# A change to a kernel

A Trainium2 kernel in raw Bass. Each change is traced through the code before it is run; then its result is given, and at the end why.

## The inputs

From the reference program:

~~~python
D_MODEL = 1024
BATCH = 1
SEQ = 1024
DEPTH = 2
DEC_BATCH = 8
DEC_SEQ = 4
PAST_LEN = 4096
PAGE_SIZE = 128
N_MIXERS = 2
HEAD_DIM = 64
A_HEADS = 12
A_KV_HEADS = 4
A_GROUP = A_HEADS // A_KV_HEADS
WINDOW = 128
BLOCK = 128
W_BUF = min(WINDOW, PAST_LEN)
B_WIDTH = 768
B_GROUPS = 4
B_GROUP_DIM = B_WIDTH // B_GROUPS
CHUNK = 128
X_HEADS = 4
X_WIDTH = X_HEADS * HEAD_DIM
N_MEM = 256
D_FF = 2816
CONV_W = 3
N_A = (DEPTH + 1) // 2
N_B = DEPTH // 2
A_Q = A_HEADS * HEAD_DIM
A_KV = A_KV_HEADS * HEAD_DIM
A_IN = A_Q + 2 * A_KV + X_WIDTH
A_OUT = A_Q + X_WIDTH
B_IN = 2 * B_WIDTH + X_WIDTH
B_OUT = B_WIDTH + X_WIDTH
EPS = 1e-6
NEG = -1e30
kernel_name = 'swa_sink_gmlp_chunk_memattn_convffn_step'
~~~

The reference program's inputs, by name, type and shape:

~~~text
x_prompt: float32 [1, 1024, 1024]
x_sample: float32 [8, 4, 1024]
cache_win_k: float32 [1, 8, 128, 4, 64]
cache_win_v: float32 [1, 8, 128, 4, 64]
cache_mem_k: float32 [2, 8, 256, 4, 64]
cache_mem_v: float32 [2, 8, 256, 4, 64]
state_conv: float32 [2, 8, 2, 2816]
mem_prompt: float32 [1, 256, 1024]
norm1_g: float32 [2, 1024]
norm2_g: float32 [2, 1024]
mem_norm_g: float32 [2, 1024]
w_in_a: float32 [1, 1024, 1536]
q_norm_a: float32 [1, 64]
k_norm_a: float32 [1, 64]
sinks_a: float32 [1, 12]
w_out_a: float32 [1, 1024, 1024]
w_in_b: float32 [1, 1024, 1792]
v_norm_b: float32 [1, 768]
w_s_b: float32 [1, 4, 128, 128]
b_s_b: float32 [1, 4, 128]
w_out_b: float32 [1, 1024, 1024]
w_mem_kv: float32 [2, 1024, 512]
xq_norm: float32 [2, 64]
xk_norm: float32 [2, 64]
w_ffn_in: float32 [2, 1024, 5632]
conv_w: float32 [2, 3, 2816]
conv_b: float32 [2, 2816]
w_down: float32 [2, 2816, 1024]
~~~

## The kernel

This version passes the check below. Parts that the changes do not touch are left out, as marked.

~~~python
from contextlib import ExitStack
import concourse.bass as bass
from concourse import mybir
F32 = mybir.dt.float32
F32R = mybir.dt.float32r
ACT = mybir.ActivationFunctionType
ALU = mybir.AluOpType
AX = mybir.AxisListType.X
P = 128
D_MODEL = 1024
KD = D_MODEL // P
SEQ = 1024
# ... lines 13 to 15 left out
T = TS + SEQ
# ... lines 17 to 23 left out
D_FF = 2816
NF = D_FF // P
NG = NF // 2
EPS = 1e-6
N_MEMU = 8
IN_A, IN_B, OUT_U = 12, 14, 8
FFN_UNITS = 3 * NF
R_INA = 0
R_OUTA = R_INA + IN_A
R_INB = R_OUTA + OUT_U
R_OUTB = R_INB + IN_B
S_INA = N_MEMU
S_OUTA = S_INA + IN_A
S_FFN = [S_OUTA + OUT_U, 0]
S_INB = S_FFN[0] + FFN_UNITS
S_OUTB = S_INB + IN_B
S_FFN[1] = S_OUTB + OUT_U
N_STREAM = S_FFN[1] + FFN_UNITS
O_OUTA = S_OUTA
O_INB = O_OUTA + OUT_U
# ... lines 44 to 105 left out
HT, HC = T // 2, T // 4
HK = KD // 2
HB = HK * P
NPAIR = 2 * NG
NPROD = 7
GPAIRS = 2
NGRP = (NG - 1) // GPAIRS
# ... lines 113 to 121 left out
SPILL = {"B11": 0, "T4": 1, "B21": 2, "B22": 3, "T1": 4, "T2": 5, "T3": 6}
DBLOCK = ["T2", "B11", "T1", "T3", "B21", "B22", "T4"]
# ... lines 124 to 132 left out
def down_unit(f):
    return 1 + 6 * (f // 2) + (4 if f // 2 < NG - 1 else 3) + f % 2
# ... lines 135 to 143 left out
def hybrid_step(nc, d, o, slopes):
    ctx = ExitStack()
    with ctx:
# ... lines 147 to 178 left out
        conv_c = put("conv_c", [P, 2, NF, 4])
        state_at = cursor[0]
        state_in = put("state_in", [P, NF, 16])
        state_out_at = cursor[0]
        state_out = put("state_out", [P, NF, 18])
# ... lines 184 to 292 left out
        t2_hi = put("t2_hi", [P, HK, HT], F32R)
# ... lines 294 to 300 left out
        t2_lo = put("t2_lo", [P, HK, HT], F32R)
# ... lines 302 to 310 left out
        t2_f = put("t2_f", [P, HK, HT])
# ... lines 312 to 331 left out
        t_buf = put("t_buf", [P, 3, HT])
# ... lines 333 to 356 left out
        rb = put("rb", [P, T])
# ... lines 358 to 371 left out
        proj = sem("chunks_projected")
# ... lines 373 to 423 left out
        silued, c_scaled = sem("silu_done"), sem("silu_scaled")
        st_copied = sem("conv_state_copied")
        halves_scaled, operand_sum = sem("second_halves_scaled"), sem("operand_sums")
        operand_cut, operand_low = sem("operand_high"), sem("operand_low")
        ffn_landed = [sem(f"ffn_raw_landed{s}") for s in range(3)]
        w_summed, w_cut, w_ready = sem("weight_sums"), sem("weight_block_high"), sem("weight_block_low")
        prod = sem("products_done")
        p1_copied, taken = sem("first_product_copied"), sem("pair_parts_taken")
        a_normed, up_scaled, g_summed = sem("conv_input_normed"), sem("up_multiplied"), sem("g_sums")
        spilled = sem("g_spilled")
        g_landed = [sem(f"g_landed{k}") for k in range(NPROD)]
        g_cut, g_ready = sem("g_high"), sem("g_low")
        added, p1_added = sem("down_parts_added"), sem("first_products_added")
        std_done, std_added = sem("last_down_projected"), sem("last_down_added")
        spill = nc.dram_tensor("g_spill", [NG - 1, P, NPROD, HT], F32).ap()
        flat_hi = w_hi[:, :, :].rearrange("p s n -> p (s n)")
        flat_lo = w_lo[:, :, :].rearrange("p s n -> p (s n)")
        flat_sum = w_sum[:, :, :].rearrange("p s n -> p (s n)")
        def block_of(flat, j):
            if j < NPROD * NPAIR:
                return flat[:, HB * (j % 4):HB * (j % 4 + 1)]
# ... lines 445 to 451 stand in the diff
                return block_of(flat_sum, j)
            at = DB * ["S1", "S2", "S4", "S3"].index(name)
            flat = sums_odd if (pair - NPAIR) % 2 == 1 or pair == NPAIR else sums_even
            return flat[:, at:at + DB].rearrange("p (m n) -> p m n", m=GPAIRS)
        def freed_by(j):
            b = j - NPROD * NPAIR
            return j - 4 if b < 0 else NPROD * NPAIR - 4 + b // 2 if b < 8 else j - 8
        def done(l, j):
            return FFN_PROD * l + j + 1
        def raw_unit(v):
            return (raw[:, 0], raw[:, 1], raw2[:, :])[v % 3]
        def raw_turn(l, v):
            in_two = [u for u in range(2 * NPAIR, 2 * NPAIR + DPAIRS) if u % 3 == v % 3]
            return 16 * ((F_UNITS * l + v) // 3 + 1 + len(in_two) * l + len([u for u in in_two if u <= v]))
        def weight_part(name, v):
            if v < 2 * NPAIR:
                n = v // 2
                a, b = raw_unit(2 * n), raw_unit(2 * n + 1)
# ... lines 470 to 473 left out
        def cut_at(l, name, k):
            at = {"B11": 2 * k, "T1": 2 * k + 1, "T2": 8 + k, "B22": 10, "T3": 11, "B21": 12, "T4": 13}[name]
            return 14 * l + at + 1
        def sum_at(l, name, k):
            at = {"T1": k, "T2": 4 + 3 * k, "T3": 5 + 3 * k if k < 3 else 15, "T4": 6 + 3 * k if k < 3 else 14}[name]
            return 16 * l + at + 1
# ... lines 480 to 495 left out
        def _(sp):
# ... lines 497 to 531 left out
            def load_unit(l, v):
# ... lines 533 to 544 left out
                else:
                    src = d["w"][S_FFN[l] + down_unit(2 * NG - 2 + v - 2 * NPAIR - DPAIRS)]
# ... lines 547 to 553 left out
            def store_g(l, i):
                sp.wait_ge(g_summed, 4 * ((NG - 1) * l + i + 1))
                sp.dma_start(spill[i, :, 0:4, :], c_buf[:, :, :].rearrange("p f (h n) -> p (f h) n", h=2)) \
                    .then_inc(spilled, 16)
                sp.dma_start(spill[i, :, 4:7, :], t_buf[:, :, :]).then_inc(spilled, 16)
# ... lines 559 to 563 left out
            def ffn(l):
# ... lines 565 to 577 left out
                sp.wait_ge(spilled, 32 * ((NG - 1) * l + GPAIRS))
# ... lines 579 to 584 left out
                sp.wait_ge(spilled, 32 * (NG - 1) * (l + 1))
                for g in range(NGRP):
                    for q in range(NOP):
                        if g + 1 < NGRP:
                            if q == 0 and g > 0:
                                sp.wait_ge(prod, done(l, NPROD * (NPAIR + NOP * g) - 1))
                            for k in range(2 * q, min(2 * q + 2, NPROD)):
                                if g == 0 and k == NPROD - 1:
                                    sp.wait_ge(up_scaled, 3 * NG * (l + 1))
# ... lines 594 to 600 left out
            sp.wait_ge(proj, 3 * (R_INA + IN_A))
# ... lines 602 to 623 left out
            sp.wait_ge(proj, 3 * (R_INB + IN_B))
# ... lines 625 to 629 left out
            stream(O_OUTB + 2, O_OUTB + OUT_U, S_OUTB - O_OUTB)
            ffn(1)
        @block.gpsimd
        def _(pool):
            def low(slot, n, hi, lo):
                pool.wait_ge(hi_cut, n + 1)
                pool.tensor_tensor(lo, raw[:, slot], hi.bitcast(F32), ALU.subtract).then_inc(prepped, 1)
# ... lines 637 to 646 left out
            def low_pairs(n0, pairs):
                with pool.Fori(0, pairs) as i:
                    for s in range(2):
                        low_up(2 * i + n0 + s, s, s)
            def low_block(l, j, name, v):
                pool.wait_ge(w_cut, done(l, j))
                whole = sum_of(j, name) if name[0] == "S" else weight_part(name, v)
                pool.tensor_tensor(block_of(flat_lo, j), whole, block_of(flat_hi, j).bitcast(F32), ALU.subtract) \
                    .then_inc(w_ready, 1)
            def slot_free(l, j):
                if j < 4:
                    pool.wait_ge(proj, 3 * ((R_OUTA, R_OUTB)[l] + 7 + j // 2))
                else:
                    pool.wait_ge(prod, done(l, freed_by(j)))
            def sum_block(l, pair, j, name, a, b, op, after=None):
                if pair < NPAIR or pair == NPAIR and name in ("S3", "S4"):
                    slot_free(l, j)
                elif pair == NPAIR:
                    pool.wait_ge(taken, 6 * (NPAIR * (l + 1) - 1))
# ... lines 666 to 672 stand in the diff
            def pair_first(l, n):
                j, v = NPROD * n, 2 * n
                low_block(l, j, "A11", v)
                pool.wait_ge(ffn_landed[(v + 1) % 3], raw_turn(l, v + 1))
                sum_block(l, n, j + 1, "S1", weight_part("A21", v), weight_part("A22", v), ALU.add)
            def pair_middle(l, n):
                j, v = NPROD * n, 2 * n
                sum_block(l, n, j + 2, "S2", weight_part("A11", v), block_of(flat_sum, j + 1), ALU.subtract, after="S1")
                pool.wait_ge(w_summed, sums(l, n, "S2"))
                low_block(l, j + 1, "S1", v)
                sum_block(l, n, j + 3, "S4", weight_part("A12", v), block_of(flat_sum, j + 2), ALU.add)
                pool.wait_ge(w_summed, sums(l, n, "S4"))
                low_block(l, j + 2, "S2", v)
                low_block(l, j + 3, "S4", v)
            def pair_last(l, n):
                j, v = NPROD * n, 2 * n
                sum_block(l, n, j + 4, "S3", weight_part("A21", v), weight_part("A11", v), ALU.subtract)
                low_block(l, j + 4, "S3", v)
                low_block(l, j + 5, "A12", v)
                low_block(l, j + 6, "A22", v)
            def down_weights(l, p):
# ... lines 694 to 698 left out
                sum_block(l, pair, j + DPOS["S2"], "S2", weight_part("A11", v), s1_sum, ALU.subtract, after="S1")
                if p > 0:
                    sum_block(l, pair, j + DPOS["S4"], "S4", weight_part("A12", v), s2_sum, ALU.add, after="S2")
                    sum_block(l, pair, j + DPOS["S3"], "S3", weight_part("A21", v), weight_part("A11", v), ALU.subtract)
# ... lines 703 to 705 left out
                if p == 0:
                    sum_block(l, pair, j + DPOS["S3"], "S3", weight_part("A21", v), weight_part("A11", v), ALU.subtract)
# ... lines 708 to 712 left out
            def low_out_and_add(w, l, o_out):
                for oo in range(KD):
                    if oo + 2 < OUT_U:
# ... lines 716 to 767 left out
            for l in range(2):
                m = mx[l]
                pool.wait_ge(proj, 3 * ((R_INA + IN_A) if l == 0 else (R_INB + IN_B)))
# ... lines 771 to 840 left out
        def _(pe):
# ... lines 842 to 857 left out
            def unit(n, r, slot, w=None, early=None, after=None, cut=None, ws=None, inside=None):
                pe.wait_ge(prepped, n + 1)
                for c in range(NCH):
# ... lines 861 to 863 left out
                    if cut is not None:
                        chunk(slot, slot, c, CUT_ORDER[cut][AHEAD if c == 0 else 0:],
                              lambda k: pe.wait_ge(mx[cut]["o_done"], past(cut, "o_done") + KD * c + CUT_ORDER[cut].index(k) + 1),
                              first=c > 0).then_inc(proj, 1)
                    else:
# ... lines 869 to 873 left out
                        chunk(slot, slot if ws is None else ws, c, range(KD), landed).then_inc(proj, 1)
# ... lines 875 to 923 left out
            def front():
                for q, (u, c) in enumerate(FRONT_X):
# ... lines 926 to 931 left out
                    chunk(u, u, c, range(KD), landed).then_inc(proj, 1)
# ... lines 933 to 1130 left out
            def prompt_attention(l):
# ... lines 1132 to 1154 left out
                def first_outputs():
                    pe.wait_ge(prepped, (O_OUTA, O_OUTB)[l] + 1)
                    pe.wait_ge(m["exped"], 2 * M)
                    pe.wait_ge(freed[0], 3 * ((R_OUTA, R_OUTB)[l] // 2))
# ... lines 1159 to 1274 left out
            def gate_up(l):
                w, r0 = 2 * l + 1, (R_OUTA, R_OUTB)[l]
                operands = [(b11_hi, b11_lo), (t1_hi, t1_lo), (t2_hi, t2_lo), (b22_hi, b22_lo), (t3_hi, t3_lo),
                            (b21_hi, b21_lo), (t4_hi, t4_lo)]
                last_part = [("B11", 3), ("T1", 3), ("T2", 1), ("B22", 0), ("T3", 0), ("B21", 0), ("T4", 0)]
                for n in range(NPAIR):
                    before = 6 * (NPAIR * l + n)
                    for pos in range(NPROD):
                        j = NPROD * n + pos
                        if n == 0:
                            pe.wait_ge(operand_low, cut_at(l, *last_part[pos]))
                            if pos == 0:
                                pe.wait_ge(freed[0], 3 * ((r0 + 6) // 2 + 1))
                            if pos == 1:
                                pe.wait_ge(freed[1], 3 * ((r0 + 7) // 2) + 1)
                            if pos == 2:
                                pe.wait_ge(freed[1], 3 * ((r0 + 7) // 2 + 1))
                        elif pos in (0, 2):
                            pe.wait_ge(taken, before - (1 if pos == 0 else 0))
                        if pos in (3, 4):
                            pe.wait_ge(taken, before + pos - 2)
                        if pos == 5:
                            pe.wait_ge(p1_copied, NPAIR * l + n + 1)
                        if pos == 6:
                            pe.wait_ge(taken, before + 4)
                        pe.wait_ge(w_ready, done(l, j))
                        product(CHAIN[pos], j, operands[pos], range(HK), pos in (0, 1, 2), True)
# ... lines 1302 to 1308 stand in the diff
                ends = 6 * NPAIR * (l + 1)
                for p in range(DPAIRS):
                    g = p // NOP
                    before = NPROD * (DPAIRS * l + p)
                    slots = [down_slot(p), 0, 1, down_slot(p), 0, 1, down_slot(p)]
                    for pos in range(NPROD):
                        j = NPROD * (NPAIR + p) + pos
                        if p % NOP == 0:
                            pe.wait_ge(g_ready, NPROD * (NGRP * l + g) + pos + 1)
                        if pos == 0 and p == 0:
                            pe.wait_ge(silued, NF * (l + 1))
                        if pos == 0 and p == 1:
                            pe.wait_ge(taken, ends)
                        if pos == 0 and p >= 2:
                            pe.wait_ge(added, before - NPROD)
                        if pos in (1, 2):
                            if p == 0:
                                pe.wait_ge(taken, ends - (1 if pos == 1 else 3))
                            else:
# ... lines 1328 to 1332 left out
            def last_down(l):
                parts = NPROD * DPAIRS * (l + 1)
                v = 2 * NPAIR + DPAIRS
                pe.wait_ge(up_scaled, 3 * NG * (l + 1))
# ... lines 1337 to 1358 left out
            for l in range(2):
# ... lines 1360 to 1402 left out
                s0, r0 = (O_OUTA, R_OUTA) if l == 0 else (O_OUTB, R_OUTB)
                for s in range(2):
                    unit(s0 + s, r0 // 2, s, cut=l if s == 0 else None)
                with pe.Fori(1, OUT_U // 2) as i:
# ... lines 1407 to 1410 left out
        def _(act):
            def scopy(out, in_):
                return act.activation(out, in_, ACT.Copy)
            def high_of_unit(n, slot, dst, free=None, turn=None):
# ... lines 1415 to 1419 left out
                scopy(dst, raw[:, slot]).then_inc(hi_cut, 1)
            def high_up(n, r):
                high_of_unit(n, n % 2, w_hi[:, r % 2], (proj, 3 * (r - 1)) if r >= 2 else None)
# ... lines 1423 to 1437 left out
            def front_root(beside):
# ... lines 1439 to 1442 left out
                for c in range(NCH):
                    act.wait_ge(spread, c + 1)
                    scopy(rb[:, c * CH:(c + 1) * CH], ps[:, FRONT_RB[c], 0:CH]).then_inc(rb_taken, 1)
            def load_table(function):
                act.activation(cols[:, 7:8], cols[:, 6:7], function)
            def norm_root_of(w, c):
                act.wait_ge(ssq_sum, NCH * (w - 1) + c + 2)
                act.activation(rb[:, c * CH:(c + 1) * CH], ps[:, norm_bank(w, c), 0:CH], ACT.Sqrt, bias=cols[:, 0:1],
# ... lines 1451 to 1462 left out
            def high_front(n):
                free = None
                if n >= 2:
                    kind, q = FRONT[n - 2]
                    free = (proj, 5 if q == 0 else 3 * (q + 1)) if kind == "in" else (mem_proj, q + 1)
# ... lines 1468 to 1476 left out
            scopy(w_hi[:, 0, 0:D_MODEL // 2], raw[:, 0, 0:D_MODEL // 2]).then_inc(first_hi, 1)
            act.wait_ge(gain_landed, 16)
            for e in range(KD * NCH):
                if e == 2:
                    act.wait_ge(raw_landed[0], 16)
                    scopy(w_hi[:, 0, D_MODEL // 2:], raw[:, 0, D_MODEL // 2:]).then_inc(hi_cut, 1)
                if e == KD:
                    act.wait_ge(raw_landed[1], 16)
                    scopy(w_hi[:, 1, 0:D_MODEL // 2], raw[:, 1, 0:D_MODEL // 2]).then_inc(first_hi, 1)
                    scopy(w_hi[:, 1, D_MODEL // 2:], raw[:, 1, D_MODEL // 2:]).then_inc(hi_cut, 1)
# ... lines 1487 to 1520 left out
            def memory_step(u):
# ... lines 1522 to 1526 left out
                if u in (5, 6):
                    l = u - 5
                    act.wait_ge(mem_vt, l + 1)
                    scopy(mem_v[:, l, :, :], ps[:, 7, :].rearrange("p (k f) -> p k f", k=2)).then_inc(mem_vd, 1)
# ... lines 1531 to 1534 left out
            def sample_step(l, step, a=0):
                m = mx[l]
                ss = s_stat if l == 0 else s_stat1
                def spread_batches(at, n, src):
                    dst = sp_pad[:, at:at + n, :].rearrange("p j (c u r) -> p (j c) u r", c=4, u=4)
                    scopy(dst[:, :, 0:4:3, :], src.rearrange("p (q b r) -> p q b r", b=2, r=16)) \
# ... lines 1541 to 1556 left out
                if step == "new turn":
                    act.wait_ge(m["s_turned"], past(l, "s_turned") + 2)
                    scopy(sp_new[:, :, :], ps[0:TS, 7, 0:384].rearrange("p (j n) -> p j n", j=3)) \
# ... lines 1560 to 1564 left out
                if step == "window values":
                    act.wait_ge(m["s_pv"], past(l, "s_pv") + 1)
                    scopy(s_p[:, 0:2, :].rearrange("p j n -> p (j n)"), ps[:, 7, :]).then_inc(m["s_o_taken"], 1)
                if step == "memory values":
                    act.wait_ge(m["s_pv"], past(l, "s_pv") + (2 if l == 0 else 1))
                    if l == 0:
                        scopy(s_p[:, 2:4, :].rearrange("p j n -> p (j n)"), ps[:, 7, :]).then_inc(m["s_o_taken"], 1)
                    else:
                        scopy(s_p[:, 3, :], ps[:, 7, 256:512]).then_inc(m["s_o_taken"], 1)
            def prompt_attention(l):
# ... lines 1575 to 1595 left out
                def take(n):
# ... lines 1597 to 1605 left out
                    scopy(pt[:, n % 2, b0 * P:4 * P].rearrange("p (b r k) -> p r b k", r=2, k=64),
                          ps[:, 4:6, at + 64 * b0:at + 256].rearrange("p r (b k) -> p r b k", k=64)) \
                        .then_inc(m["pturned_taken"], 1)
                def cut(e):
# ... lines 1610 to 1619 left out
                    scopy(h_hi[:, k, cs], z[:, out_tile(l, k), cs]).then_inc(m["o_cut"], 1)
                def take_values(q):
                    act.wait_ge(m["turned"], q + 1 if q < 2 else q + 2)
                    scopy(v_tok[:, 2 * q:2 * q + 2, :].rearrange("p b n -> p (b n)"), ps[:, 4 + q if q < 2 else 7, :]) \
# ... lines 1624 to 1633 left out
                for it in range(0 if l == 1 else 2, M + 2):
# ... lines 1635 to 1639 left out
                    if l == 0 and it == 2:
                        act.wait_ge(m["turned"], 3)
                        scopy(k_tok[:, :], ps[0:TS, 7, 0:256]).then_inc(m["turned_taken"], 1)
                        scopy(v_tok[0:TS, NB, :], ps[0:TS, 7, 256:512]).then_inc(m["turned_taken"], 1)
# ... lines 1644 to 1653 left out
            def high_block(l, j, name, v):
                if j < 4:
                    act.wait_ge(proj, 3 * ((R_OUTA, R_OUTB)[l] + 7 + j // 2))
                else:
                    act.wait_ge(prod, done(l, freed_by(j)))
                if name[0] == "S":
                    pair = j // NPROD
                    act.wait_ge(w_summed, sums(l, pair, name))
                    whole = sum_of(j, name)
                else:
                    u = v + 1 if v < 2 * NPAIR and name == "A22" else v
                    act.wait_ge(ffn_landed[u % 3], raw_turn(l, u))
                    whole = weight_part(name, v)
                scopy(block_of(flat_hi, j), whole).then_inc(w_cut, 1)
            UP_NAMES = ["A11", "S1", "S2", "S4", "S3", "A12", "A22"]
            DOWN_NAMES = ["S2", "A11", "S1", "S3", "A12", "S4", "A22"]
            def high_weights(l, j):
                n, pos = j // NPROD, j % NPROD
                if n < NPAIR:
                    high_block(l, j, UP_NAMES[pos], 2 * n)
                elif n < NPAIR + DPAIRS:
                    high_block(l, j, DOWN_NAMES[pos], 2 * NPAIR + n - NPAIR)
            def operand_gain(l, k):
# ... lines 1677 to 1682 stand in the diff
                    act.activation(t1_hi[:, k, :], t1_f[:, k, :], ACT.Copy, scale=operand_gain(l, k)).then_inc(operand_cut, 1)
                else:
                    act.activation(b22_f[:, k, :], x[:, oo, HT:], ACT.Copy, scale=operand_gain(l, oo)).then_inc(halves_scaled, 1)
            def whole_of(t):
                return t[:, :, :].rearrange("p k n -> p (k n)")
            def high_g(l, g, k):
                act.wait_ge(g_landed[k], 16 * (NGRP * l + g + 1))
                scopy(g_hi[g % 2][k][:, :, :], g_f[g % 2][k][:, :, :]).then_inc(g_cut, 1)
            def tap2(l, i, s):
                f = 2 * i + s
                act.wait_ge(a_normed, NF * l + f + 1)
                cc = conv_c[:, l, f, :]
                if s == 1:
                    act.wait_ge(silued, NF * l + f)
                act.activation(c_prompt, a_buf[:, s, TS:T], ACT.Identity, bias=cc[:, 3:4], scale=cc[:, 2:3])
                act.activation(c_smp[:, s, :].rearrange("p (b t) -> p b t", b=DEC_BATCH),
                               ss_in[:, s, :].rearrange("p (b t) -> p b t", b=DEC_BATCH)[:, :, 2:6], ACT.Identity,
                               bias=cc[:, 3:4], scale=cc[:, 2:3]).then_inc(c0_done, 1)
            def silu(l, i, s):
                act.wait_ge(conv_done, NF * l + 2 * i + s + 1)
                if s == 0:
                    act.wait_ge(spilled, 32 * ((NG - 1) * l + i))
                act.activation(c_buf[:, s, TS:T], c_prompt, ACT.Silu)
                act.activation(c_buf[:, s, 0:TS], c_smp[:, s, :], ACT.Silu).then_inc(silued, 1)
            def copy_first(l, n):
                act.wait_ge(prod, done(l, NPROD * n))
                if n == 1:
                    act.wait_ge(ssq_sum, NCH * (2 * l + 1) + 1)
                if n >= 2:
                    act.wait_ge(taken, 6 * (NPAIR * l + n - 1))
                scopy(halves_of(first_of(n)), chain_banks(0)).then_inc(p1_copied, 1)
# ... lines 1714 to 1721 stand in the diff
                high_weights(l, 3)
                scopy(whole_of(b22_hi), whole_of(b22_f)).then_inc(operand_cut, 1)
                for n in range(NPAIR):
                    i, up = n // 2, n % 2
                    for pos in range(NPROD):
                        j = NPROD * n + pos
                        if pos == 0:
                            copy_first(l, n)
                        if n == 0 and pos == 0:
                            act.wait_ge(operand_sum, sum_at(l, "T3", 3))
                            scopy(whole_of(t3_hi), whole_of(t3_f)).then_inc(operand_cut, 1)
                        if n == 0 and pos == 1:
                            for k in range(HK):
                                act.activation(b21_f[:, k, :], x[:, HK + k, 0:HT], ACT.Copy, scale=operand_gain(l, HK + k)) \
                                    .then_inc(halves_scaled, 1)
                            act.wait_ge(halves_scaled, 2 * HK * (l + 1))
                            scopy(whole_of(b21_hi), whole_of(b21_f)).then_inc(operand_cut, 1)
                        if n == 0 and pos == 2:
                            act.wait_ge(operand_sum, sum_at(l, "T4", 3))
                            scopy(whole_of(t4_hi), whole_of(t4_f)).then_inc(operand_cut, 1)
                        if j + 4 < NPROD * NPAIR:
                            high_weights(l, j + 4)
                        else:
                            b = 2 * (j + 4 - NPROD * NPAIR)
                            if pos == 5:
                                silu(l, i, 1)
                            high_g(l, 0, b // 2)
                            high_weights(l, NPROD * NPAIR + b)
                            high_weights(l, NPROD * NPAIR + b + 1)
# ... lines 1751 to 1757 stand in the diff
                        if up and pos == 1:
                            silu(l, i, 0)
                            tap2(l, i, 1)
                        if up and pos == 5 and n < NPAIR - 1:
                            silu(l, i, 1)
                for p in range(DPAIRS):
# ... lines 1764 to 1774 stand in the diff
                if l == 0 and u < 2:
                    act.wait_ge(first_scaled, u + 1)
                else:
                    act.wait_ge(freed[u % 2], 3 * (r // 2) + 3)
                if l == 1 and t < 12 and u < IN_B - 1:
                    act.activation(z[:, t, :], z[:, t, :], ACT.Gelu).then_inc(m["gelud"], 1)
                if t in stat_tiles(l):
                    slot = u % 2
                    if l == 1 and t < 12:
                        act.wait_ge(m["gelud"], u - 1)
                    if l == 0 and u >= 2:
                        act.wait_ge(m["z_stat"], u - 1)
                    if l == 1 and u >= 2:
                        slot = 0 if u == 2 else 1
                        act.wait_ge(m["z_normed"], NCH if u == 2 else 2 * NCH)
                        if u >= 4:
                            act.wait_ge(m["z_sq_added"], u - 3)
                    zs = z_sq if l == 0 else z_sq1
# ... lines 1793 to 1799 left out
            for l in range(2):
# ... lines 1801 to 1807 left out
                for n, (kind, u) in enumerate(FRONT if l == 0 else [("in", v) for v in range(IN_B)]):
# ... lines 1809 to 1832 left out
                    if l == 0:
                        if u == 5:
                            act.wait_ge(sel_t_doubled, 16 * 9)
                            scopy(sel_r[:, :, :], sel_t[:, 0:SEL_ALL, :]).then_inc(sel_cut, 1)
# ... lines 1837 to 1854 left out
                if l == 1:
                    for n in range(NB + 1):
# ... lines 1857 to 1860 left out
                        scopy(vn_tok[0:w, n % 2, :], banks(6 * (n % 2), 2, 768)[0:w]).then_inc(m["gate_taken"], 1)
# ... lines 1862 to 1866 left out
                if l == 1:
                    act.wait_ge(conv_done, NF)
# ... lines 1869 to 1871 left out
                o0, r0 = (O_OUTA, R_OUTA) if l == 0 else (O_OUTB, R_OUTB)
                act.wait_ge(outs, 16 * n_out[0])
                for oo in range(KD):
                    if oo + 2 < OUT_U:
                        high_up(o0 + oo + 2, r0 + oo + 2)
                    else:
                        high_weights(l, oo + 2 - OUT_U)
# ... lines 1879 to 1897 left out
                act.wait_ge(st_copied, NF * (l + 1))
# ... lines 1899 to 1913 left out
        def _(dve):
            TT, TSC, STT = dve.tensor_tensor, dve.tensor_scalar, dve.scalar_tensor_tensor
            def low_of_h(w, e):
# ... lines 1917 to 1920 left out
                STT(out=h_lo[:, k, cs], in0=x[:, k, cs], scalar=gain[:, g_i, k:k + 1], in1=h_hi[:, k, cs].bitcast(F32),
                    op0=ALU.mult, op1=ALU.subtract).then_inc(h_ready, 1)
            def norm_rstd(w):
# ... lines 1924 to 1927 left out
                for c in range(NCH):
                    cs = slice(c * CH, (c + 1) * CH)
                    dve.wait_ge(rooted, NCH * (w - 1) + c + 2)
                    dve.reciprocal(rb[:, cs], rb[:, cs]).then_inc(rb_taken, 1)
            def low_of_mem(l):
                for k in range(KD):
                    dve.wait_ge(mem_hc, KD * l + k + 1)
                    STT(out=hm_lo[:, k, :], in0=mem_x[:, k, :], scalar=gain[:, 4 + l, k:k + 1],
                        in1=hm_hi[:, k, :].bitcast(F32), op0=ALU.mult, op1=ALU.subtract).then_inc(mem_hr, 1)
            def add_mem_squares(ks):
                for k in ks:
# ... lines 1939 to 1941 left out
                    TT(mem_ssq[:, :], mem_ssq[:, :], mem_sq[:, k % 2, :], ALU.add).then_inc(mem_add, 1)
# ... lines 1943 to 1945 left out
            def take_mem(r):
# ... lines 1947 to 1950 left out
                TT(dst[:, 2 * l + q % 2, :], ps[:, 3 * ((u + 1) % 2) + r % 2, 0:N_MEM], mem_rb[:, :], ALU.mult) \
                    .then_inc(mem_taken, 1)
            def low_front(n):
                dve.wait_ge(hi_cut, n + 1)
                TT(w_lo[:, n % 2], raw[:, n % 2], w_hi[:, n % 2].bitcast(F32), ALU.subtract).then_inc(prepped, 1)
            def take_first(q):
                u, c = FRONT_X[q]
                dve.wait_ge(proj, q + 1)
                dve.tensor_copy(z_sq[:, u, c * CH:(c + 1) * CH], ps[:, 3 * u + c, 0:CH]).then_inc(freed[u], 1)
            def first_half(u):
                half = slice(0, D_MODEL // 2)
                dve.wait_ge(first_hi, u + 1)
                TT(w_lo[:, u, half], raw[:, u, half], w_hi[:, u, half].bitcast(F32), ALU.subtract).then_inc(first_lo, 1)
            def second_half(u):
                half = slice(D_MODEL // 2, D_MODEL)
                dve.wait_ge(hi_cut, u + 1)
                TT(w_lo[:, u, half], raw[:, u, half], w_hi[:, u, half].bitcast(F32), ALU.subtract).then_inc(prepped, 1)
# ... lines 1968 to 1978 left out
            def add_x_squares(ks):
                for k in ks:
# ... lines 1981 to 1983 left out
                    TT(x_sq[0][:, 0, :], x_sq[0][:, 0, :], x_sq[k // 4][:, k % 4, :], ALU.add).then_inc(added_x, 1)
# ... lines 1985 to 2021 left out
            def sample_step(l, step, a=0):
# ... lines 2023 to 2033 left out
                if step == "window top":
# ... lines 2035 to 2038 left out
                    TT(ss[:, 1, 0:3], ss[:, 0, 0:3], nsink_s[:, :], ALU.min).then_inc(m["s_biased"], 1)
                    dve.wait_ge(m["s_biased"], 5)
                    TT(ss[:, 3, 0:3], ss[:, 1, 0:3], nsink_s[:, :], ALU.subtract).then_inc(m["s_max"], 1)
# ... lines 2042 to 2045 left out
                if step == "window sums":
                    dve.wait_ge(m["s_exped"], past(l, "s_exped") + 1)
                    TT(ss[:, 0, 0:3], ss[:, 2, 0:3], ss[:, 4, 0:3], ALU.add).then_inc(m["s_recip"], 1)
# ... lines 2049 to 2084 left out
            def prompt_attention(l):
# ... lines 2086 to 2138 left out
                def low(e):
# ... lines 2140 to 2142 left out
                    TT(h_lo[:, k, cs], z[:, out_tile(l, k), cs], h_hi[:, k, cs].bitcast(F32), ALU.subtract) \
                        .then_inc(m["o_done"], 1)
                def gate():
                    def bias(q, w):
# ... lines 2147 to 2151 left out
                        TT(mv, src, (bb4 if q == 0 else bb)[:, :, :], ALU.add).then_inc(m["gate_biased"], 1)
                    def multiply(q, w):
# ... lines 2154 to 2157 left out
                        TT(zz, mv, zz, ALU.mult).then_inc(m["gate_mult"], 1)
# ... lines 2159 to 2197 left out
                    if it >= M:
                        for e in range(4 * (it - M), min(4 * (it - M) + 4, 7)):
                            low(e)
                for e in range(7, KD * NCH):
                    low(e)
            def early_operands(l, oo):
                g_k, k = gain[:, 2 + l, oo % HK:oo % HK + 1], oo % HK
                r0 = (R_OUTA, R_OUTB)[l]
                if oo < HK:
                    if oo == 0:
                        dve.wait_ge(operand_cut, cut_at(l, "B11", 0))
                    dve.wait_ge(freed[oo % 2], 3 * ((r0 + oo) // 2 + 1))
                    TT(t1_f[:, k, :], x[:, k, HT:], x[:, k, 0:HT], ALU.subtract).then_inc(operand_sum, 1)
                    TT(t2_f[:, k, :], x[:, k, HT:], x[:, k, 0:HT], ALU.subtract)
                    dve.wait_ge(operand_cut, cut_at(l, "B11", k))
                    STT(out=b11_lo[:, k, :], in0=x[:, k, 0:HT], scalar=g_k, in1=b11_hi[:, k, :].bitcast(F32),
                        op0=ALU.mult, op1=ALU.subtract).then_inc(operand_low, 1)
                    dve.wait_ge(operand_cut, cut_at(l, "T1", k))
# ... lines 2216 to 2221 stand in the diff
                    if oo == KD - 1:
                        low_t2(l)
                    STT(out=t3_f[:, k, :], in0=x[:, k, HT:], scalar=g_k, in1=b22_f[:, k, :], op0=ALU.mult,
                        op1=ALU.subtract).then_inc(operand_sum, 1)
                    if oo < KD - 1:
                        add_t4(l, k)
            def add_t4(l, k):
                dve.wait_ge(operand_sum, sum_at(l, "T2", k))
# ... lines 2230 to 2237 stand in the diff
                TT(t2_lo[:, 3, :], t2_f[:, 3, :], t2_hi[:, 3, :].bitcast(F32), ALU.subtract).then_inc(operand_low, 1)
            def whole_of(t):
                return t[:, :, :].rearrange("p k n -> p (k n)")
            def low_operand(l, name, lo, whole, hi):
                dve.wait_ge(operand_cut, cut_at(l, name, 0))
                TT(whole_of(lo), whole_of(whole), whole_of(hi).bitcast(F32), ALU.subtract).then_inc(operand_low, 1)
            def low_g(l, g, k):
                dve.wait_ge(g_cut, NPROD * (NGRP * l + g) + k + 1)
                TT(g_lo[g % 2][k][:, :, :], g_f[g % 2][k][:, :, :], g_hi[g % 2][k][:, :, :].bitcast(F32), ALU.subtract) \
                    .then_inc(g_ready, 1)
            def norm_rstd_of(w, c):
                cs = slice(c * CH, (c + 1) * CH)
                dve.wait_ge(rooted, NCH * (w - 1) + c + 2)
                dve.reciprocal(rb[:, cs], rb[:, cs]).then_inc(rb_taken, 1)
            def ffn(l):
                by_batch = lambda ap: ap.rearrange("p (b t) -> p b t", b=DEC_BATCH)
                first, second = slice(0, HT), slice(HT, T)
                w = 2 * l + 1
                def parts_taken(n, e):
                    dve.wait_ge(taken, 6 * (NPAIR * l + n) + e)
                def product_done(n, pos):
                    dve.wait_ge(prod, done(l, NPROD * n + pos))
                def p1_plus(n, slot, out):
                    dve.wait_ge(p1_copied, NPAIR * l + n + 1)
                    TT(halves_of(out), chain_banks(slot), halves_of(first_of(n)), ALU.add).then_inc(taken, 1)
                def plus(slot, out):
                    TT(halves_of(out), chain_banks(slot), halves_of(out), ALU.add).then_inc(taken, 1)
                def norm_second(n, s):
                    dve.wait_ge(rb_taken, NCH * (w + 1))
                    TT(a_buf[:, s, second], a_buf[:, s, second], rb[:, second], ALU.mult)
# ... lines 2268 to 2273 left out
                def finish_a(n, i):
                    parts_taken(n, 5)
                    dve.tensor_copy(by_batch(ss_in[:, 0, :])[:, :, 2:6], by_batch(a_buf[:, 0, 0:TS])).then_inc(a_normed, 1)
                    dve.wait_ge(a_normed, NF * l + 2 * i + 1)
                    state(i, 0)
                def finish_b(n, i):
                    parts_taken(n, 6)
                    TT(by_batch(ss_in[:, 1, :])[:, :, 2:6], by_batch(a_buf[:, 1, 0:TS]), by_batch(rb[:, 0:TS]), ALU.mult)
                    TT(a_buf[:, 1, TS:HT], a_buf[:, 1, TS:HT], rb[:, TS:HT], ALU.mult).then_inc(a_normed, 1)
                    dve.wait_ge(a_normed, NF * l + 2 * i + 2)
                    state(i, 1)
                def tap(i, s, back):
                    f = 2 * i + s
                    cc = conv_c[:, l, f, :]
                    if back == 1:
                        dve.wait_ge(c0_done, NF * l + f + 1)
                    else:
                        dve.wait_ge(conv1, 2 * (NF * l + f) + 1)
# ... lines 2292 to 2294 left out
                    if back == 1:
                        ins.then_inc(conv1, 1)
                        dve.wait_ge(a_pre, NF * l + f + 1)
                    else:
                        dve.wait_ge(conv1, 2 * (NF * l + f) + 2)
# ... lines 2300 to 2303 left out
                def scale(i, s):
                    dve.wait_ge(silued, NF * l + 2 * i + s + 1)
                    TT(c_buf[:, s], c_buf[:, s], rb[:, :], ALU.mult).then_inc(c_scaled, 1)
                def times_up(n, i, s, half, t, e):
                    parts_taken(n, e)
                    out = g_last if i == NG - 1 else c_buf
                    TT(out[:, s, half], c_buf[:, s, half], t_buf[:, t, :], ALU.mult).then_inc(up_scaled, 1)
                def g_sum(i, t):
                    made = 4 * ((NG - 1) * l + i)
                    if t == 0:
                        dve.wait_ge(up_scaled, 3 * (NG * l + i + 1))
                        TT(t_buf[:, 0, :], c_buf[:, 0, second], c_buf[:, 0, first], ALU.subtract).then_inc(g_summed, 1)
                    if t == 1:
                        TT(t_buf[:, 2, :], c_buf[:, 0, second], c_buf[:, 1, second], ALU.subtract).then_inc(g_summed, 1)
                    if t == 2:
                        dve.wait_ge(g_summed, made + 1)
                        TT(t_buf[:, 1, :], t_buf[:, 0, :], c_buf[:, 1, second], ALU.subtract).then_inc(g_summed, 1)
                    if t == 3:
                        dve.wait_ge(g_summed, made + 3)
                        TT(c_buf[:, 0, second], c_buf[:, 1, first], t_buf[:, 1, :], ALU.add).then_inc(g_summed, 1)
                def gate_pair(i):
                    n = 2 * i
                    if i > 0:
                        times_up(n - 1, i - 1, 0, second, 0, 3)
                        times_up(n - 1, i - 1, 1, second, 1, 4)
                    product_done(n, 1)
                    p1_plus(n, 1, a_buf[:, 1, second])
                    if i > 0:
                        times_up(n - 1, i - 1, 1, first, 2, 6)
                    else:
                        low_operand(l, "B22", b22_lo, b22_f, b22_hi)
                    product_done(n, 2)
                    p1_plus(n, 2, a_buf[:, 0, second])
                    if i > 0:
                        g_sum(i - 1, 0)
                        g_sum(i - 1, 1)
                    else:
                        low_operand(l, "T3", t3_lo, t3_f, t3_hi)
                    product_done(n, 3)
                    parts_taken(n, 2)
                    plus(1, a_buf[:, 0, second])
# ... lines 2345 to 2358 stand in the diff
                        norm_rstd_of(w, 0)
                        norm_rstd_of(w, 1)
                    product_done(n, 5)
                    dve.wait_ge(rb_taken, NCH * w + 2)
                    TT(halves_of(a_buf[:, 0, first]), chain_banks(0), halves_of(rb[:, first]), ALU.mult).then_inc(taken, 1)
                    if i == 0:
                        norm_rstd_of(w, 2)
                        norm_second(n, 0)
                        norm_second(n, 1)
                    finish_a(n, i)
                    product_done(n, 6)
                    p1_plus(n, 2, a_buf[:, 1, first])
                def up_pair(i):
                    n = 2 * i + 1
                    finish_b(n - 1, i)
                    tap(i, 0, 1)
                    tap(i, 0, 2)
                    product_done(n, 1)
                    dve.wait_ge(spilled, 32 * ((NG - 1) * l + i))
                    p1_plus(n, 1, t_buf[:, 1, :])
                    product_done(n, 2)
                    p1_plus(n, 2, t_buf[:, 0, :])
                    tap(i, 1, 1)
                    product_done(n, 3)
                    parts_taken(n, 2)
                    plus(1, t_buf[:, 0, :])
                    tap(i, 1, 2)
                    product_done(n, 4)
                    plus(2, t_buf[:, 1, :])
                    if i == NG - 1:
# ... lines 2389 to 2391 left out
                    dve.wait_ge(c_scaled, NF * l + 2 * i + 1)
                    out = g_last if i == NG - 1 else c_buf
                    TT(halves_of(out[:, 0, first]), chain_banks(0), halves_of(c_buf[:, 0, first]), ALU.mult).then_inc(taken, 1)
                    if i == NG - 1:
                        low_g(l, 0, 1)
                    product_done(n, 6)
                    p1_plus(n, 2, t_buf[:, 2, :])
                    scale(i, 1)
                    if i == NG - 1:
                        low_g(l, 0, 2)
                        low_g(l, 0, 3)
                    dve.wait_ge(c_scaled, NF * l + 2 * i + 2)
                def down_pair(p):
# ... lines 2405 to 2410 left out
                    for pos in range(NPROD):
# ... lines 2412 to 2420 left out
                        else:
                            TT(halves_of(outs_[pos]), halves_of(outs_[pos]), chain_banks(slots[pos]), ALU.add).then_inc(added, 1)
                        if g == NGRP - 1 and 2 <= pos <= 4:
                            dve.wait_ge(added, before + (2 if pos == 2 else pos))
                            out = (x[:, b, first], x[:, a, second], x[:, b, second])[pos - 2]
                            TT(out, out, acc1[:, q, :], ALU.add).then_inc(p1_added, 1)
                        if p == 0 and pos < 3:
                            low_g(l, 0, 4 + pos)
                        if (p, pos) in LAST_UP:
                            t = LAST_UP.index((p, pos))
                            times_up(NPAIR - 1, NG - 1, (0, 1, 1)[t], (second, second, first)[t], t, (3, 4, 6)[t])
                        if g + 1 < NGRP and (q, pos) in G_AT:
                            low_g(l, g + 1, G_AT.index((q, pos)))
                def add_last(q):
# ... lines 2435 to 2437 left out
                    TT(xx, xx, ps[:, std_bank(q), 0:CH], ALU.add).then_inc(std_added, 1)
                dve.wait_ge(operand_sum, sum_at(l, "T3", 3))
                for i in range(NG):
# ... lines 2441 to 2453 left out
            for l in range(2):
# ... lines 2455 to 2465 left out
                for n, (kind, u) in enumerate(FRONT if l == 0 else [("in", v) for v in range(IN_B)]):
                    if kind == "mem":
                        take_mem(u)
                        if n == 4:
                            dve.wait_ge(rb_taken, NCH)
                            for v in range(2):
                                TT(z[:, unit_tiles(0)[v], :], z_sq[:, v, :], rb[:, :], ALU.mult).then_inc(first_scaled, 1)
# ... lines 2473 to 2479 left out
                    for c in range(NCH):
# ... lines 2481 to 2484 left out
                        dve.wait_ge(proj, 3 * (r0 + u) + c + 1)
# ... lines 2486 to 2488 left out
                        TT(z[:, unit_tiles(l)[u], cs], ps[:, 3 * (u % 2) + c, 0:CH], rb[:, cs], ALU.mult) \
# ... lines 2490 to 2500 left out
                    if l == 1 and 4 <= u < 9:
# ... lines 2502 to 2504 left out
                        TT(z_sq1[:, 0, :], z_sq1[:, 0, :], z_sq1[:, 1, :], ALU.add).then_inc(m["z_sq_added"], 1)
# ... lines 2506 to 2528 left out
                r0 = R_OUTA if l == 0 else R_OUTB
                def add_out(oo, c):
                    dve.wait_ge(proj, 3 * (r0 + oo) + c + 1)
                    xx = x[:, oo, c * CH:(c + 1) * CH]
                    TT(xx, xx, ps[:, 3 * (oo % 2) + c, 0:CH], ALU.add).then_inc(freed[oo % 2], 1)
# ... lines 2534 to 2538 left out
def kernel(**inputs):
# ... lines 2540 to 2558 left out
    for l in range(2):
# ... lines 2560 to 2563 left out
        down = list(a["w_down"][l].reshape(NF, P, D_MODEL))
        stream.append(gate[0])
        for g in range(NG):
            stream += [up[2 * g], gate[2 * g + 1], up[2 * g + 1]]
            if g < NG - 1:
# ... lines 2569 to 2613 left out
    arrays = {
# ... lines 2615 to 2629 left out
        "state": a["state_conv"].reshape(2, DEC_BATCH * 2, NF, P).transpose(0, 3, 2, 1),
# ... lines 2631 to 2637 left out
    out_shapes = {
        "y": (P, KD, T), "win_k_s": (DEC_BATCH, BLOCK, 256), "win_v_s": (DEC_BATCH, BLOCK, 256),
        "win_k_p": (P, 2, BLOCK), "win_v_p": (P, 2, BLOCK), "chunk_p": (P, 6, BLOCK), "chunk_s": (P, 6, TS),
        "mem_k": (P, 4, N_MEM), "mem_v": (P, 4, N_MEM), "state": (2, P, NF, 18),
# ... lines 2642 to 2663 left out
~~~

## The check

Each version is built for the chip and then run in the instruction-level simulator with its race detector on. The run must end, and the outputs must be finite and agree with the reference within bounds. A version can fail by a data race, a semaphore race, a deadlock, NaN or inf, wrong values, a read of memory that it has not written, or a refusal by the build. The simulator fills memory that was never written with NaN and refuses most reads of bytes that still belong to an earlier tile.

## Change 1, to the kernel above

~~~diff
--- before.py
+++ after.py
@@ -445,7 +445,7 @@
             at = DB * ((j - NPROD * NPAIR + 4) % 8)
             return flat[:, at:at + DB].rearrange("p (m n) -> p m n", m=GPAIRS)
         sums_odd = s1[:, :, :].rearrange("p s n -> p (s n)")
-        sums_even = t_buf[:, :, :].rearrange("p s n -> p (s n)")
+        sums_even = rb[:, :]
         def sum_of(j, name):
             pair = j // NPROD
             if pair < NPAIR or pair == NPAIR and name in ("S3", "S4"):
@@ -666,7 +666,7 @@
                 if pair == NPAIR + 1:
                     pool.wait_ge(taken, 6 * NPAIR * (l + 1))
                 if pair == NPAIR + 2:
-                    pool.wait_ge(up_scaled, 3 * NG * (l + 1))
+                    pool.wait_ge(c_scaled, NF * (l + 1))
                 if after is not None:
                     pool.wait_ge(w_summed, sums(l, pair, after))
                 pool.tensor_tensor(sum_of(j, name), a, b, op).then_inc(w_summed, 1)
@@ -1302,7 +1302,7 @@
                         if n == 0 and pos == 2:
                             norm_mean(w, 0)
                             norm_mean(w, 1)
-                        if n == 0 and pos == 4:
+                        if n == 0 and pos == 5:
                             pe.wait_ge(rooted, NCH * (w - 1) + 2)
                             norm_mean(w, 2)
             def down(l):
@@ -1677,6 +1677,10 @@
                 return gain[:, 2 + l, k:k + 1]
             def early_operands(l, oo):
                 k = oo % HK
+                if oo == KD - 1:
+                    act.wait_ge(proj, 3 * ((R_OUTA, R_OUTB)[l] + OUT_U))
+                    act.wait_ge(operand_sum, sum_at(l, "T2", 2))
+                    scopy(t2_hi[:, 0:3, :], t2_f[:, 0:3, :]).then_inc(operand_cut, 1)
                 if oo < HK:
                     act.activation(b11_hi[:, k, :], x[:, k, 0:HT], ACT.Copy, scale=operand_gain(l, k)).then_inc(operand_cut, 1)
                     act.wait_ge(operand_sum, sum_at(l, "T1", k))
@@ -1714,8 +1718,6 @@
             def ffn(l):
                 w = 2 * l + 1
                 act.wait_ge(halves_scaled, 2 * HK * l + HK)
-                act.wait_ge(operand_sum, sum_at(l, "T2", 2))
-                scopy(t2_hi[:, 0:3, :], t2_f[:, 0:3, :]).then_inc(operand_cut, 1)
                 act.wait_ge(operand_sum, sum_at(l, "T2", 3))
                 scopy(t2_hi[:, 3, :], t2_f[:, 3, :]).then_inc(operand_cut, 1)
                 high_weights(l, 2)
@@ -1751,7 +1753,7 @@
                         if n == 0 and pos == 3:
                             norm_root_of(w, 0)
                             norm_root_of(w, 1)
-                        if n == 0 and pos == 4:
+                        if n == 0 and pos == 5:
                             norm_root_of(w, 2)
                         if not up and pos == 5:
                             tap2(l, i, 0)
@@ -1764,11 +1766,11 @@
                     g, q = p // NOP, p % NOP
                     for pos in range(NPROD):
                         j = NPROD * (NPAIR + p) + pos
-                        high_weights(l, j + 8)
                         if p == 0 and pos < 3:
                             high_g(l, 0, 4 + pos)
                         if g + 1 < NGRP and (q, pos) in G_AT:
                             high_g(l, g + 1, G_AT.index((q, pos)))
+                        high_weights(l, j + 8)
             def mixer_square(l, u):
                 m = mx[l]
                 r, t = (R_INA, R_INB)[l] + u, unit_tiles(l)[u]
@@ -2216,6 +2218,11 @@
                     STT(out=t1_lo[:, k, :], in0=t1_f[:, k, :], scalar=g_k, in1=t1_hi[:, k, :].bitcast(F32),
                         op0=ALU.mult, op1=ALU.subtract).then_inc(operand_low, 1)
                 else:
+                    if oo == KD - 1:
+                        dve.wait_ge(operand_cut, cut_at(l, "T2", 0))
+                        dve.wait_ge(operand_sum, sum_at(l, "T4", 2))
+                        TT(t2_lo[:, 0:3, :], t2_f[:, 0:3, :], t2_hi[:, 0:3, :].bitcast(F32), ALU.subtract) \
+                            .then_inc(operand_low, 1)
                     dve.wait_ge(halves_scaled, 2 * HK * l + k + 1)
                     STT(out=t2_f[:, k, :], in0=t2_f[:, k, :], scalar=g_k, in1=b22_f[:, k, :], op0=ALU.mult,
                         op1=ALU.subtract).then_inc(operand_sum, 1)
@@ -2230,8 +2237,6 @@
                 STT(out=t4_f[:, k, :], in0=x[:, HK + k, 0:HT], scalar=gain[:, 2 + l, HK + k:HK + k + 1],
                     in1=t2_f[:, k, :], op0=ALU.mult, op1=ALU.add).then_inc(operand_sum, 1)
             def low_t2(l):
-                dve.wait_ge(operand_cut, cut_at(l, "T2", 0))
-                TT(t2_lo[:, 0:3, :], t2_f[:, 0:3, :], t2_hi[:, 0:3, :].bitcast(F32), ALU.subtract).then_inc(operand_low, 1)
                 add_t4(l, HK - 1)
                 dve.wait_ge(operand_sum, sum_at(l, "T4", 3))
                 dve.wait_ge(operand_cut, cut_at(l, "T2", 1))
@@ -2345,14 +2350,13 @@
                     if i > 0:
                         g_sum(i - 1, 2)
                         g_sum(i - 1, 3)
-                        parts_taken(n, 3)
-                        norm_second(n, 0)
                     else:
                         low_operand(l, "B21", b21_lo, b21_f, b21_hi)
                     product_done(n, 4)
                     plus(2, a_buf[:, 1, second])
                     if i > 0:
                         parts_taken(n, 4)
+                        norm_second(n, 0)
                         norm_second(n, 1)
                     else:
                         low_operand(l, "T4", t4_lo, t4_f, t4_hi)
~~~

### Trace

1. Hunks in order.
 - `sums_even` moves from `t_buf` to `rb`.
 - Pool's guard for `pair == NPAIR + 2` becomes `c_scaled >= NF*(l+1)`.
 - PE's `norm_mean(w, 2)` moves from pos 4 to pos 5 of n = 0.
 - ACT's first T2 high copy moves from `ffn` into `early_operands` at oo = 7, behind a `proj` wait.
 - ACT's `norm_root_of(w, 2)` moves to pos 5.
 - In the down loop, `high_weights(l, j + 8)` goes behind the `high_g` calls.
 - DVE's first T2 low moves to the top of oo = 7, with an added wait on T4,2, and leaves `low_t2`.
 - DVE's `norm_second(n, 0)` for i > 0 moves behind `plus(2, ...)`, and `parts_taken(n, 3)` goes.

2. Size of `rb`. T is twice HT. SEQ is 1024 and the sample part is 8*4 = 32, so T = 1056 fp32. `flat_hi` is cut into 8 down blocks by `DB * (... % 8)` and into 4 blocks of HB = 4*128 = 512, so DB = 256. The last sum starts at 3*256 = 768 and ends at 1024, inside 1056. The Pool and ACT operands are plain SBUF fp32 in both places. Fits.

3. Does anything still need `rb` when Pool writes it? Printed FFN readers are `norm_rstd_of`, `norm_second`, the pos 5 TT of each gate pair, `finish_b`, and `scale`. The last is `scale(NG-1, 1)`, whose increment brings `c_scaled` to 22*(l+1) = NF*(l+1). The earlier readers precede it on DVE's strict FIFO. `times_up` reads `c_buf` and `t_buf`, not `rb`. The new guard therefore covers the last printed reader, and the old `up_scaled` guard protected `t_buf`, which the sums no longer touch.

4. Does the next norm overwrite live sums? In layer 0 the sums end with pair NPAIR + 18. ACT reads each sum before `w_cut`, and Pool before `w_ready`. PE waits on `w_ready` for each product, DVE adds the products to x, and the next mean is of that x. A later write to `rb` is behind that chain. Between pairs NPAIR+2 and NPAIR+4 the rewrite is ordered by Pool's `low_block`, which waits on `w_cut`. Whether another buffer is laid over `rb` stands in left-out lines.

5. Can the Pool guard hang? DVE reaches `scale(NG-1, 1)` within the last up pair. It depends on `low_g(l, 0, 1)` and the products of that pair, whose weights are older than NPAIR + 2. The old guard needed `down_pair` as well, so the new one is met earlier.

6. `norm_mean(w, 2)` after product 5 of n = 0. It waits on `rooted` NCH*(w-1)+2, the root of chunk 0, which ACT issues at pos 3. ACT at pos 5 runs `high_weights(l, 9)`, needing product `freed_by(9)` = 5, which PE finishes before the mean. Then comes root 2, then `tap2(l, 0, 0)`, which needs `a_normed` from `finish_a`, after `norm_rstd_of(w, 2)`. ACT issues root 2 before that tap, so no cycle forms.

7. Does DVE need chunk 2 sooner? The pos 5 TT waits on `rb_taken` NCH*w + 2, chunks 0 and 1. These cover 0:704, and `first` is 0:528. `norm_rstd_of(w, 2)` stands after it, then `norm_second` waits on NCH*(w+1). Values hold. A squares buffer overwritten before the later mean is guarded at n = 1 by `copy_first`'s wait on `ssq_sum` NCH*(2*l+1)+1, which is the third mean. The one DVE write newly alongside the mean is `a_buf[:, 0, first]`. Where the squares lie is left out. `a_buf[:, 0, second]` is already written at pos 2, before the third mean, so full-width squares in that row are not plausible.

8. T2 counts. `cut_at` gives B11/T1 values 1 to 8, T2,0 = 9 and T2,1 = 10 (plus 14*l). ACT makes 8 cuts at oo 0 to 3, the ninth at oo = 7 and the tenth in `ffn`. DVE's `operand_low` makes 8, then 9 at oo = 7, then 10 in `low_t2`. PE's pos 2 waits for 10. `operand_sum` at oo 4, 5, 6 yields T2, T3, T4 each time: T2,2 = 11 and T4,2 = 13, both made before DVE's oo = 7. T2,3 = 14, T4,3 = 15, T3,3 = 16 still follow in order.

9. Can the `proj` wait in `early_operands` hang? It asks for 3*(R_OUT + 8), the end of output unit 7. PE's unit 7 needs its high part, issued by ACT at oo = 5, and bank set 1 freed from unit 5 by DVE. Neither waits on ACT's oo = 7. DVE at oo = 7 waits on `operand_cut` 9 after work PE does not need for unit 7. With PE past all projections, any `h_hi` or `h_lo` bytes under `t2_hi` and `t2_lo` are free; DVE inherits this through `operand_cut`. The DVE TT reads rows 0:3 of `t2_f`, while the following STT writes row 3.

10. ACT's down loop. The old order gave `high_g` a fresh wait on product j. Is a write now early? At p = 0, pos 0 the previous weights are b = 7, with `freed_by` = NPROD*NPAIR - 4 + 3 = 153, the last up product. At p = 4, q = 0, pos 0 the previous call was for block j + 7, which waited on product j - 1, the last product of the preceding group. The `g_hi` set of that parity is therefore read out. SP also waits on that group's last product before loading for g > 0.

11. Can `high_g` now starve weights? When ACT stands at block j, weights through j + 7 are cut, so pair p is complete and PE can run it. The load k = 6 in group 0 waits on `up_scaled`, produced by DVE in `down_pair` at `LAST_UP`, with weights seven blocks ahead already cut. `LAST_UP`, `G_AT` and SP's unit order are left out. A raw slot turned every three units needs only pair p's weights to admit pair p + 3, and those are cut.

12. `norm_second(n, 0)` for i > 0. `taken` 3 marks `plus(1, a_buf[:, 0, second])`. The multiply now stands behind `parts_taken(n, 4)`, which implies 3. It precedes `finish_a`, whose `a_normed` increment releases ACT's tap, so the tap sees scaled data. `g_sum(i-1, 3)` touches other buffers.

13. Weighing. No certain fault appears. The riskiest new access is Pool's write of the even sums into `rb`, closed by `pool.wait_ge(c_scaled, NF * (l + 1))` and the in-order DVE readers before the last `scale`. Remaining risk lies in unseen overlays and in the reordered ACT waits. The forecast is that the version passes.

Verdict before the run: it passes the check (chance of passing: 84 in 100).

### Result

The version passed the check. It also gave the right result on a Trainium2 chip.

## Why change 1 passed

A near version deadlocked:

~~~text
DeadlockException: Deadlock detected!
simulate(): machine quiescent with 17 timeline(s) still parked — deadlock:
  core 0 I-1289: parked on SemWait { wait: SyncWait { sync_type: semaphore, id: 234, ant_name: Some("weight_block_high"), wait_mode: sem_ge_imm, wait_value: Some(11), wait_reg: None }, receive_overhead_ns: 35 }
  core 0 I-21555: parked on SemWait { wait: SyncWait { sync_type: semaphore, id: 239, ant_name: Some("conv_input_normed"), wait_mode: sem_ge_imm, wait_value: Some(1), wait_reg: None }, receive_overhead_ns: 8 }
[cut]
~~~

From that version to this one:

~~~diff
--- before.py
+++ after.py
@@ -1754,5 +1754,5 @@
                             norm_root_of(w, 0)
                             norm_root_of(w, 1)
-                        if n == 0 and pos == 6:
+                        if n == 0 and pos == 5:
                             norm_root_of(w, 2)
                         if not up and pos == 5:
~~~

The most fragile place is ACT at `n == 0`, `pos == 5`. `norm_root_of(w, 2)` stands before `tap2(l, i, 0)`, and this order comes from the code.

`tap2` waits on `a_normed >= NF * l + f + 1`, which is 1 for layer 0. Its increment is in DVE's `finish_a`, behind `norm_rstd_of(w, 2)`, which waits on the third root through `rooted`.

The near version issues that root at `pos == 6`. ACT meets the tap at `pos == 5` first, so ACT waits for DVE and DVE waits for a root that ACT has not reached.

The message fits. I-21555, parked on `conv_input_normed` for 1, is likely ACT's tap. I-1289, parked on `weight_block_high` for 11, is likely Pool's `low_block` for block 10. At `pos == 5` ACT runs `high_weights(l, 9)`, which brings the count to 10; block 10 is cut only at `pos == 6`. The other parked timelines are cut from the message.

The `rb` sums are closed separately. `pool.wait_ge(c_scaled, NF * (l + 1))` follows the last printed reader, `scale(NG-1, 1)`, at 22 for layer 0 and 44 for layer 1. No run shows what a weaker guard there would do: not run.

The trace in hindsight. The forecast was right. Step 6 decided it: it places root 2 before `tap2(l, 0, 0)` on ACT and the tap's increment behind `norm_rstd_of(w, 2)`, exactly the order whose reversal deadlocks the near version. Recounted: `freed_by(9)` = 5, the T2,2 to T3,3 sums 11, 13, 14, 15, 16, T2 cuts 9 and 10, and `freed_by` 153 for b = 7. Steps 3, 7 and 9 rest partly on unseen overlays; step 7 guesses where the squares lie. Steps 4, 10 and 11 use an unprinted `NOP`, and 11 also unprinted `LAST_UP`, `G_AT` and load order. The bank that the moved third mean writes was not examined, and its lines are left out. The simulator pass settles these for the simulator; the chip result was right as well.

To carry over. When a producer step is moved later in one engine's stream, check every wait on that same engine that it would then follow, and trace whether the awaited increment comes through another engine that needs the moved step.
